# Attention probabilities are transposed by the vector engine in pieces instead of through PSUM, with a new side-step count and a later schedule for values, gate transpose and output

A Trainium2 kernel in raw Bass, reviewed for correctness before it was run.

## The reference

~~~python
import math
import jax, jax.numpy as jnp
from jax import lax
import numpy as np
D_MODEL = 2048
BATCH = 1
SEQ = 256
DEPTH = 2
HEAD_DIM = 128
ATTN_HEADS = 12
ATTN_WIDTH = ATTN_HEADS * HEAD_DIM
DILATION_PATTERNS = ((128, 1), (512, 4), (2048, 16))
ATTN_BLOCK = 128
CONV_WIDTH = 1536
CONV_KERNEL = 3
RET_HEADS = 12
RET_HEAD_DIM = 128
RET_WIDTH = RET_HEADS * RET_HEAD_DIM
RET_CHUNK = 128
ROPE_BASE = 10000.0
NORM_EPS = 1e-6
IN_WIDTHS = (ATTN_WIDTH, ATTN_WIDTH, ATTN_WIDTH, ATTN_WIDTH,
             CONV_WIDTH, CONV_WIDTH, CONV_WIDTH, CONV_WIDTH,
             RET_WIDTH, RET_WIDTH, RET_WIDTH, RET_WIDTH,
             D_MODEL, D_MODEL, D_MODEL)
N_IN = sum(IN_WIDTHS)
kernel_name = "hybrid_dilated_conv_retention_gated_merge"
def rms_norm(x, g):
    xf = x.astype(jnp.float32)
    y = xf * lax.rsqrt(jnp.mean(xf * xf, axis=-1, keepdims=True) + NORM_EPS)
    return (y * g.astype(jnp.float32)).astype(x.dtype)
def dilated_pattern_attn(q, k, v, window, dil):
    B, S, H, E = q.shape
    n = S // dil
    w = window // dil
    blk = math.gcd(n, ATTN_BLOCK)
    nblk = n // blk
    qs = q.reshape(B, nblk, blk, dil, H, E)
    pad = ((0, 0), (w, 0), (0, 0), (0, 0), (0, 0))
    kp = jnp.pad(k.reshape(B, n, dil, H, E), pad)
    vp = jnp.pad(v.reshape(B, n, dil, H, E), pad)
    kidx = (jnp.arange(nblk) * blk)[:, None] + jnp.arange(blk + w)[None, :]
    kb = kp[:, kidx]
    vb = vp[:, kidx]
    qpos = (jnp.arange(nblk) * blk)[:, None] + jnp.arange(blk)[None, :]
    kpos = kidx - w
    dist = qpos[:, :, None] - kpos[:, None, :]
    mask = (kpos[:, None, :] >= 0) & (dist >= 0) & (dist <= w)
    s = jnp.einsum('bnqrhe,bnkrhe->bnrhqk', qs, kb) * (E ** -0.5)
    s = jnp.where(mask[None, :, None, None], s, -jnp.inf)
    m = jnp.max(s, axis=-1)
    p = jnp.exp(s - m[..., None])
    l = jnp.sum(p, axis=-1)
    o = jnp.einsum('bnrhqk,bnkrhe->bnqrhe', p, vb)
    m_t = m.transpose(0, 1, 4, 2, 3)
    l_t = l.transpose(0, 1, 4, 2, 3)
    o = (o / l_t[..., None]).reshape(B, S, H, E)
    lse = (m_t + jnp.log(l_t)).reshape(B, S, H)
    return o, lse
def dilated_mixture_attn(q, k, v):
    q = q.astype(jnp.float32); k = k.astype(jnp.float32); v = v.astype(jnp.float32)
    outs, lses = [], []
    for window, dil in DILATION_PATTERNS:
        o, lse = dilated_pattern_attn(q, k, v, window, dil)
        outs.append(o); lses.append(lse)
    alpha = jax.nn.softmax(jnp.stack(lses, 0), axis=0)
    return jnp.einsum('gbsh,gbshe->bshe', alpha, jnp.stack(outs, 0))
def causal_short_conv(u, w, b):
    K = w.shape[0]
    S = u.shape[1]
    up = jnp.pad(u, ((0, 0), (K - 1, 0), (0, 0)))
    y = b + w[K - 1] * u
    for j in range(K - 1):
        y = y + w[j] * up[:, j:j + S]
    return y
def rotary(x, pos):
    half = x.shape[-1] // 2
    inv_freq = ROPE_BASE ** (-jnp.arange(half, dtype=jnp.float32) / half)
    ang = pos[:, None] * inv_freq[None, :]
    cos = jnp.cos(ang)[None, :, None, :]
    sin = jnp.sin(ang)[None, :, None, :]
    x1, x2 = x[..., :half], x[..., half:]
    return jnp.concatenate([x1 * cos - x2 * sin, x1 * sin + x2 * cos], axis=-1)
def retention(q, k, v):
    B, S, H, E = q.shape
    C = RET_CHUNK
    nc = S // C
    pos = jnp.arange(S, dtype=jnp.float32)
    q = rotary(q.astype(jnp.float32), pos)
    k = rotary(k.astype(jnp.float32), pos) * (E ** -0.5)
    v = v.astype(jnp.float32)
    log_gamma = jnp.log1p(-jnp.exp2(-5.0 - jnp.arange(H, dtype=jnp.float32)))
    idx = jnp.arange(C, dtype=jnp.float32)
    rel = idx[:, None] - idx[None, :]
    decay_mask = jnp.where(rel[None] >= 0,
                           jnp.exp(jnp.maximum(rel, 0.0)[None] * log_gamma[:, None, None]), 0.0)
    q_decay = jnp.exp((idx + 1.0)[None, :] * log_gamma[:, None])[None, :, :, None]
    k_decay = jnp.exp((C - 1.0 - idx)[None, :] * log_gamma[:, None])[None, :, :, None]
    chunk_decay = jnp.exp(C * log_gamma)[None, :, None, None]
    def chunks(t):
        return t.reshape(B, nc, C, H, E).transpose(1, 0, 3, 2, 4)
    def step(state, inp):
        qi, ki, vi = inp
        inner = jnp.einsum('bhqe,bhke->bhqk', qi, ki) * decay_mask[None]
        o = jnp.einsum('bhqk,bhke->bhqe', inner, vi) \
            + jnp.einsum('bhqe,bhef->bhqf', qi, state) * q_decay
        state = state * chunk_decay + jnp.einsum('bhke,bhkf->bhef', ki * k_decay, vi)
        return state, o
    state0 = jnp.zeros((B, H, E, E), jnp.float32)
    _, o = lax.scan(step, state0, (chunks(q), chunks(k), chunks(v)))
    o = o.transpose(1, 0, 3, 2, 4).reshape(B, S, H, E)
    return o * lax.rsqrt(jnp.mean(o * o, axis=-1, keepdims=True) + NORM_EPS)
def hybrid_layer(x, pre_g, post_g, w_in, conv_w, conv_b, w_branch_a, w_branch_c, w_branch_r, w_out):
    B, S, _ = x.shape
    h = rms_norm(x, pre_g)
    proj = h @ w_in
    cuts, acc = [], 0
    for wdt in IN_WIDTHS[:-1]:
        acc += wdt
        cuts.append(acc)
    (q_a, k_a, v_a, z_a, u_c, b_c, c_c, z_c,
     q_r, k_r, v_r, z_r, g_a, g_c, g_r) = jnp.split(proj, cuts, axis=-1)
    ah = lambda t: t.reshape(B, S, ATTN_HEADS, HEAD_DIM)
    o_a = dilated_mixture_attn(ah(q_a), ah(k_a), ah(v_a)).reshape(B, S, ATTN_WIDTH).astype(x.dtype)
    o_a = o_a * jax.nn.silu(z_a)
    o_c = b_c * causal_short_conv(c_c * u_c, conv_w, conv_b) * jax.nn.silu(z_c)
    rh = lambda t: t.reshape(B, S, RET_HEADS, RET_HEAD_DIM)
    o_r = retention(rh(q_r), rh(k_r), rh(v_r)).reshape(B, S, RET_WIDTH).astype(x.dtype)
    o_r = o_r * jax.nn.silu(z_r)
    merged = (jax.nn.sigmoid(g_a) * (o_a @ w_branch_a)
              + jax.nn.sigmoid(g_c) * (o_c @ w_branch_c)
              + jax.nn.sigmoid(g_r) * (o_r @ w_branch_r))
    y = merged @ w_out
    return x + rms_norm(y, post_g)
def setup_inputs(seed: int = 0) -> dict:
    key = jax.random.key(seed)
    ks = jax.random.split(key, 11)
    f32 = jnp.float32
    x = jax.random.normal(ks[0], (BATCH, SEQ, D_MODEL), f32)
    pre_norm_g = 1.0 + 0.1 * jax.random.normal(ks[1], (DEPTH, D_MODEL), f32)
    post_norm_g = 1.0 + 0.1 * jax.random.normal(ks[2], (DEPTH, D_MODEL), f32)
    w_in = jax.random.normal(ks[3], (DEPTH, D_MODEL, N_IN), f32) * (D_MODEL ** -0.5)
    conv_w = jax.random.normal(ks[4], (DEPTH, CONV_KERNEL, CONV_WIDTH), f32) * (CONV_KERNEL ** -0.5)
    conv_b = 0.02 * jax.random.normal(ks[5], (DEPTH, CONV_WIDTH), f32)
    w_branch_a = jax.random.normal(ks[6], (DEPTH, ATTN_WIDTH, D_MODEL), f32) * (ATTN_WIDTH ** -0.5)
    w_branch_c = jax.random.normal(ks[7], (DEPTH, CONV_WIDTH, D_MODEL), f32) * (CONV_WIDTH ** -0.5)
    w_branch_r = jax.random.normal(ks[8], (DEPTH, RET_WIDTH, D_MODEL), f32) * (RET_WIDTH ** -0.5)
    w_out = jax.random.normal(ks[9], (DEPTH, D_MODEL, D_MODEL), f32) * (D_MODEL ** -0.5)
    return {"x": x, "pre_norm_g": pre_norm_g, "post_norm_g": post_norm_g, "w_in": w_in,
            "conv_w": conv_w, "conv_b": conv_b, "w_branch_a": w_branch_a,
            "w_branch_c": w_branch_c, "w_branch_r": w_branch_r, "w_out": w_out}
def reference(x, pre_norm_g, post_norm_g, w_in, conv_w, conv_b, w_branch_a, w_branch_c, w_branch_r, w_out):
    for layer in range(DEPTH):
        x = hybrid_layer(x, pre_norm_g[layer], post_norm_g[layer], w_in[layer],
                         conv_w[layer], conv_b[layer], w_branch_a[layer],
                         w_branch_c[layer], w_branch_r[layer], w_out[layer])
    return x
_drawn_inputs = setup_inputs
def setup_inputs(seed=0):
    import zlib
    import numpy as np
    out = dict(_drawn_inputs(seed))
    spreads = {}
    factors = {'conv_b': 3.398}
    for name, (base, spread) in spreads.items():
        noise = np.random.default_rng([zlib.crc32(name.encode()), seed]).standard_normal(out[name].shape)
        drawn = base * np.exp(spread * noise) if base else spread * noise
        out[name] = __import__('jax').numpy.asarray(drawn.astype(out[name].dtype))
    for name, factor in factors.items():
        out[name] = (out[name] * factor).astype(out[name].dtype)
    return out
~~~

## The kernel before

This version passed the check below.

Parts that the change does not touch are left out, as marked.

~~~python
import math
from contextlib import ExitStack
import numpy as np
import concourse.bass as bass
from concourse import mybir
F32 = mybir.dt.float32
F32R = mybir.dt.float32r
ALU = mybir.AluOpType
ACT = mybir.ActivationFunctionType
AX_X = mybir.AxisListType.X
P = 128
DEPTH = 2
D_MODEL = 2048
SEQ = 256
TILES = SEQ // P
WIDTH = 1536
HEADS = WIDTH // P
DILATIONS = ((128, 1), (512, 4), (2048, 16))
ROPE_BASE = 10000.0
EPS = 1e-6
COLS = 512
HPB = COLS // P
GROUPS = WIDTH // COLS
OUT_BLOCKS = D_MODEL // COLS
KT = D_MODEL // P
KT_MIX = WIDTH // P
CHUNK = 4
HALF = 2
RAW_SLOTS = 4
SPLIT_SLOTS = 4
SIDE_BANKS = 4
MIXERS = ("attention", "conv", "retention")
SECTION = {"attention": {"q": 0, "k": 1, "v": 2, "z": 3},
           "conv": {"u": 4, "b": 5, "c": 6, "z": 7},
           "retention": {"q": 8, "k": 9, "v": 10, "z": 11}}
ROLES = {"attention": "vqkz", "conv": "ucbz", "retention": "vqkz"}
GATES_AT = 12 * GROUPS
STEPS = {"attention": HPB + HPB + HPB // 2,
         "conv": 0,
         "retention": HPB + HPB // 2}
X_STEPS = TILES * KT // HPB
MERGE_STEPS = TILES * OUT_BLOCKS
CONST_PARTS = (("ident", P), ("log_count", 3 * P), ("causal", 3 * P), ("cos", TILES * 64),
               ("sin", TILES * 64), ("neg_sin", TILES * 64), ("gamma_q", TILES * HEADS),
               ("gamma_v", TILES * HEADS))
CONST_AT, CONST_COLS = {}, 0
for _name, _n in CONST_PARTS:
    CONST_AT[_name] = (CONST_COLS, CONST_COLS + _n)
    CONST_COLS += _n
PARAM_COLS = KT + 4 * KT_MIX
# ... lines 51 to 64 left out
BLOCKS = layer_blocks()
NBLOCKS = len(BLOCKS)
FIRST_HALF = [0]
for _b in BLOCKS:
    FIRST_HALF.append(FIRST_HALF[-1] + _b[2] // HALF)
HALVES = FIRST_HALF[-1]
CHUNKS = HALVES * HALF // CHUNK
BLOCK_OF = [n for n, _b in enumerate(BLOCKS) for _ in range(_b[2] // HALF)]
PER_BLOCK_GROUP = len(ROLES["attention"])
MIXER_BLOCKS = PER_BLOCK_GROUP * GROUPS + 2 * OUT_BLOCKS
AHEAD = SPLIT_SLOTS
def split_before(j):
    return [0] if j == 0 else [2 * j - 1, 2 * j]
X_HALVES = 2 * OUT_BLOCKS - 1
EARLY = SPLIT_SLOTS
LAST = NBLOCKS - 1
X_ORDER = ((0, 0), (0, 1), (1, 0), (1, 1), (0, 2), (1, 2), (0, 3), (1, 3))
XT_PARTS = ((0, 2), (2, 4), (4, 8), (8, 12), (12, 16))
# ... lines 83 to 90 left out
SIDE_STEPS = MERGE_STEP0 + MERGE_STEPS
assert NBLOCKS % 2 == 0 and SIDE_STEPS % SIDE_BANKS == 0
assert HALVES % SPLIT_SLOTS == 0 and CHUNKS % RAW_SLOTS == 0
B = KT // HALF
SQ = 32
QUADS = P // SQ
TURNS = ((0, 3), (3, 6), (6, 9), (9, 12), (12, 14), (14, 16))
def due(table, offset=0):
    out = {}
    for mixer, whats in table.items():
        for g in range(GROUPS):
            for what, at in whats:
                out.setdefault(FIRST_HALF[first_block(mixer, g)] + at + offset, []).append((what, mixer, g))
    return out
def pieces(what, at):
    return [(what + str(i), at + i) for i in range(len(TURNS))]
PE_DUE = due({
    "attention": [("scores", 4 * B), ("probs", 4 * B + 5), ("values", 4 * B + 7)],
    "conv": [],
    "retention": [("scores", 3 * B + 7), ("values", 4 * B + 3)]})
ACT_DUE = due({
    "attention": [("exp", 4 * B + 1), ("probs", 4 * B + 5), ("out", 5 * B + 5)],
    "conv": [("out", 4 * B + 6)],
    "retention": [("square", 4 * B + 3), ("out", 5 * B + 3)]}, AHEAD)
DVE_DUE = due({
    "attention": pieces("q", 2 * B) + pieces("k", 3 * B) + [("scores", 4 * B), ("sums", 4 * B + 4),
                 ("values", 4 * B + 7)] + pieces("z", 5 * B) + [("out", 5 * B + 6)],
    "conv": pieces("prod", 2 * B) + [("conv0", 2 * B + 6), ("conv1", 2 * B + 7), ("conv2", 3 * B),
             ("gate", 4 * B)] + pieces("z", 4 * B + 1) + [("product", 4 * B + 6), ("out", 4 * B + 7)],
    "retention": pieces("q", 2 * B) + pieces("k", 3 * B) + [("scores", 3 * B + 7), ("values", 4 * B + 3),
                  ("norm", 4 * B + 4), ("gate", 4 * B + 5)] + pieces("z", 4 * B + 6) + [("out", 5 * B + 4)]}, AHEAD)
EVICT_DUE = {FIRST_HALF[n + 1] - 1 + AHEAD: n for n in range(NBLOCKS - 1)}
VALUES_LATE = 1
for _n in [first_block("attention", g) for g in range(1, GROUPS)] + [first_block("conv", 0)]:
    EVICT_DUE[FIRST_HALF[_n + 1] - 1 + AHEAD + VALUES_LATE] = EVICT_DUE.pop(FIRST_HALF[_n + 1] - 1 + AHEAD)
SQUARES_FROM = B
EVICT_DUE[SQUARES_FROM + OUT_BLOCKS + 2] = EVICT_DUE.pop(FIRST_HALF[1] - 1 + AHEAD)
MERGE_BLOCK0 = first_block("retention", GROUPS) + OUT_BLOCKS
MERGE_DUE = {FIRST_HALF[MERGE_BLOCK0 + j + 1] + 2: j for j in range(OUT_BLOCKS)}
MERGE_DRAIN_DUE = {h + AHEAD: j for h, j in MERGE_DUE.items()}
RESIDUAL_DUE = FIRST_HALF[MERGE_BLOCK0 + OUT_BLOCKS] + AHEAD + 1
def build(nc, x, xT, w_in, w_attention, w_conv, w_retention, w_out, post_g, params, consts, out):
    weights = {
        "w_in": w_in.rearrange("l (k p) n -> p (l k) n", p=P),
        "attention": w_attention.rearrange("l (k p) n -> p (l k) n", p=P),
        "conv": w_conv.rearrange("l (k p) n -> p (l k) n", p=P),
        "retention": w_retention.rearrange("l (k p) n -> p (l k) n", p=P),
        "w_out": w_out.rearrange("l (k p) n -> p (l k) n", p=P),
# ... lines 139 to 141 left out
    with ExitStack() as ctx:
        def sb(name, shape, dt=F32):
            return ctx.enter_context(nc.sbuf_tensor(name, shape, dt))
        def sem(name):
            return ctx.enter_context(nc.semaphore(name))
# ... lines 147 to 169 left out
        ps = [ctx.enter_context(nc.psum_tensor(f"ps{i}", [P, COLS], F32)) for i in range(8)]
# ... lines 171 to 219 left out
        rotated = sem("rotated")
        maxes = sem("maxes")
        neg_max_ready = sem("neg_max_ready")
        exp_ready = sem("exp_ready")
        inv_ready = sem("inv_ready")
        conv_steps = sem("conv_steps")
        conv_gated = sem("conv_gated")
        out_trail = sem("out_trail")
        conv_product = sem("conv_product")
        q_turned = sem("q_turned")
        k_turned = sem("k_turned")
        prod_turned = sem("prod_turned")
        z_turned = sem("z_turned")
        o_squared = sem("o_squared")
        o_ssq_ready = sem("o_ssq_ready")
        o_mean = sem("o_mean")
        o_rstd_ready = sem("o_rstd_ready")
        ret_gated = sem("ret_gated")
        out_lead = sem("out_lead")
        merged_ready = sem("merged_ready")
        y_squared = sem("y_squared")
        y_sum_ready = sem("y_sum_ready")
        y_rstd_ready = sem("y_rstd_ready")
        residual_out = sem("residual_out")
        output_out = sem("output_out")
# ... lines 245 to 256 left out
        def step_no(l, m):
            return l * SIDE_STEPS + m - X_STEPS
        def step_ready(l, m):
            return side_ready, step_no(l, m) + 1
        def step_drained(l, m):
            return drained[m % SIDE_BANKS], step_no(l, m) // SIDE_BANKS + 2
        def side_bank_free(l, m):
            return drained[m % SIDE_BANKS], step_no(l, m) // SIDE_BANKS + 1
        def x_no(t, j):
            return X_ORDER.index((t, j))
        def x_added(l, t, j):
            return x_new[j], (l - 1) * TILES + t + 1
        def y_in_place(l, t, j):
            n = LAST - OUT_BLOCKS + 1 + j
            return evicted[n % 2], l * (TILES * NBLOCKS // 2) + TILES * (n // 2 + 1) + t + 1
        def count(semaphore, per_layer):
            return lambda l, n: (semaphore, l * per_layer + n)
        group_no = {(m, g): GROUPS * i + g for i, m in enumerate(MIXERS) for g in range(GROUPS)}
        sig_tiles = count(sig_ready, TILES * 3 * GROUPS)
        rotated_tiles = count(rotated, 2 * TILES * GROUPS)
        lead_steps = count(out_lead, TILES * 3 * GROUPS + MERGE_STEPS)
        merged_tiles = count(merged_ready, 2 * TILES * OUT_BLOCKS)
        def turned(l, what, mixer, g):
            if what == "prod":
                return prod_turned, len(TURNS) * (l * GROUPS + g + 1)
            if what == "z":
                return z_turned, len(TURNS) * (l * 3 * GROUPS + group_no[mixer, g] + 1)
            i = GROUPS * (mixer == "retention") + g
            return {"q": q_turned, "k": k_turned}[what], len(TURNS) * (l * 2 * GROUPS + i + 1)
        def lead_no(mixer, g, t):
            return TILES * group_no[mixer, g] + t + 1
        def merge_lead_no(j, t):
            return TILES * 3 * GROUPS + TILES * j + t + 1
        def bank(n, t):
            return ps[2 * (n % 2) + t]
        def side(m):
            return ps[4 + m % SIDE_BANKS]
        def tok(t):
            return slice(t * P, (t + 1) * P)
        def head(h):
            return slice(h * P, (h + 1) * P)
        def out_source(mixer, t):
            return heads4(work2[:, t, :]) if mixer == "conv" else qT[:, :, tok(t)]
        def heads4(ap):
            return ap.rearrange("p (h c) -> p h c", h=HPB)
        block = ctx.enter_context(nc.Block())
        @block.sync
        def _(sp):
            def xT_load(part):
                a, b = XT_PARTS[part]
                sp.dma_start(xT_sb[:, a:b, :], xT[:, a:b, :]).then_inc(xT_in[part], 16)
            def raw_load(l, name, tiles, col, c, a, b, i, done):
                sp.dma_start(
                    raw[:, i % RAW_SLOTS, a * COLS:b * COLS].rearrange("p (k n) -> p k n", k=b - a),
                    weights[name][:, l * tiles + c * CHUNK + a:l * tiles + c * CHUNK + b, col:col + COLS],
                ).then_inc(done, 16)
            for l in range(DEPTH):
                for n, (name, col, tiles, _what) in enumerate(BLOCKS):
                    for c in range(tiles // CHUNK):
                        i = FIRST_HALF[n] * HALF // CHUNK + c
                        if l == 0 and i == 0:
                            raw_load(l, name, tiles, col, c, 0, HALF, i, first_in)
                            xT_load(1)
# ... lines 320 to 339 left out
        def _(pool):
            def wait(semaphore, value):
                pool.wait_ge(semaphore, value)
                pool.sem_inc(pool_passed, 1)
            def rstd(src, mean_sem, mean_value, dst, width, n):
                pool.tensor_scalar(dst, src, 1.0 / width, EPS, ALU.mult, ALU.add).then_inc(mean_sem, 1)
                pool.wait_ge(mean_sem, mean_value)
                return pool.tensor_tensor(dst, dst, exponent[:, 0:n], ALU.pow)
# ... lines 348 to 352 left out
            pool.wait_ge(half_done, SPLIT_SLOTS + 2)
            pool.dma_start(cst[:, :], consts).then_inc(tables_in, 16)
            for l in range(DEPTH):
                for j in range(OUT_BLOCKS if l else 0):
# ... lines 357 to 371 left out
        def _(pe):
            def transposes(l, m, sources):
                pe.wait_ge(*side_bank_free(l, m))
                for i, s in enumerate(sources):
                    last = pe.transpose(side(m)[:, head(i)], s, ident)
                last.then_inc(side_ready, 1)
            def side_steps(l, what, mixer, g):
                m = step0(mixer, g)
                n0 = first_block(mixer, g)
                if what == "scores":
                    pe.wait_ge(*turned(l, "q", mixer, g))
                    pe.wait_ge(*turned(l, "k", mixer, g))
                    for h in range(HPB):
                        s = m + h
                        pe.wait_ge(*side_bank_free(l, s))
                        if mixer == "attention":
                            pe.matmul(side(s)[:, 0:P], qT[:, h, 0:P], kT[:, h, 0:P], start=True, stop=True)
                            pe.matmul(side(s)[:, P:3 * P], qT[:, h, P:SEQ], kT[:, h, :],
                                      start=True, stop=True).then_inc(side_ready, 1)
                        else:
                            pe.matmul(side(s)[:, 0:SEQ], kT[:, h, 0:P], qT[:, h, :], start=True, stop=True)
                            pe.matmul(side(s)[:, SEQ:3 * P], kT[:, h, P:SEQ], qT[:, h, P:SEQ],
                                      start=True, stop=True).then_inc(side_ready, 1)
                elif what == "probs":
                    pe.wait_ge(tables_in, 16)
                    for h in range(HPB):
                        s = m + HPB + h
                        pe.wait_ge(exp_ready, l * (HPB * GROUPS) + (HPB * g + h + 1))
                        pe.wait_ge(*side_bank_free(l, s))
                        for i in range(3):
                            last = pe.transpose(side(s)[:, head(i)], probs[:, h, head(i)], ident)
                        last.then_inc(side_ready, 1)
                elif what == "values":
                    pe.wait_ge(*moved_out(l, n0))
                    s0 = m + STEPS[mixer] - HPB // 2
                    for i in range(HPB):
                        pe.wait_ge(*step_drained(l, s0 - HPB + i))
                    for i in range(HPB // 2):
                        pe.wait_ge(*side_bank_free(l, s0 + i))
                        for hh in range(2):
                            h = 2 * i + hh
                            o = side(s0 + i)[:, 2 * hh * P:(2 * hh + 2) * P]
                            pe.matmul(o[:, 0:P], probsT[:, h, 0:P], v_sb[:, 0, head(h)], start=True, stop=True)
                            pe.matmul(o[:, P:2 * P], probsT[:, h, P:2 * P], v_sb[:, 0, head(h)],
                                      start=True, stop=False)
                            last = pe.matmul(o[:, P:2 * P], probsT[:, h, 2 * P:3 * P], v_sb[:, 1, head(h)],
                                             start=False, stop=True)
                        last.then_inc(side_ready, 1)
            def wait_stationary(l, n, k, tiles):
                kind, mixer, _role, j = BLOCKS[n][3]
                if n == 0 and l == 0:
                    pe.wait_ge(xT_trail, k + 1)
                elif n == 0 and k % HPB == 0:
                    for t in tiles:
                        pe.wait_ge(*step_drained(l, x_no(t, k // HPB)))
                elif kind == "branch" and j == 0 and k == 0:
                    done = TILES * GROUPS * (MIXERS.index(mixer) + 1)
                    pe.wait_ge(out_trail, l * (TILES * GROUPS * len(MIXERS)) + done)
                elif kind == "out" and j == 0 and k % HPB == 0:
                    for t in range(TILES):
                        pe.wait_ge(*step_drained(l, MERGE_STEP0 + TILES * (k // HPB) + t))
            def multiply(l, h, tiles=(0, 1)):
                n = BLOCK_OF[h]
# ... lines 435 to 458 left out
                if tiles[-1] == TILES - 1:
                    last.then_inc(half_done, 1)
                elif h == HALVES - 1:
                    last.then_inc(early_done, 1)
            def x_step(l, t, j):
                pe.wait_ge(*x_added(l, t, j))
                transposes(l, x_no(t, j), [gates[:, t, head(HPB * j + i)] for i in range(HPB)])
            for l in range(DEPTH):
                for h in range(HALVES - EARLY):
                    if l > 0 and h < EARLY:
                        continue
                    multiply(l, h)
                    for what, mixer, g in PE_DUE.get(h, []):
                        side_steps(l, what, mixer, g)
                    if h in MERGE_DUE:
                        j = MERGE_DUE[h]
                        pe.wait_ge(*merged_tiles(l, TILES * (OUT_BLOCKS + j + 1)))
                        for t in range(TILES):
                            transposes(l, MERGE_STEP0 + TILES * j + t,
                                       [merged[:, t, head(HPB * j + i)] for i in range(HPB)])
                for h in range(HALVES - EARLY, HALVES):
                    multiply(l, h, (0,))
                if l + 1 == DEPTH:
                    for h in range(HALVES - EARLY, HALVES):
                        multiply(l, h, (1,))
                    continue
                multiply(l, HALVES - 4, (1,))
                multiply(l, HALVES - 3, (1,))
                x_step(l + 1, 0, 0)
                multiply(l, HALVES - 2, (1,))
# ... lines 489 to 500 left out
        def _(act):
            def split_lead(l, h):
# ... lines 503 to 507 left out
                act.activation(w_lead[:, h % SPLIT_SLOTS, :], raw[:, i % RAW_SLOTS, part:part + HALF * COLS],
                               ACT.Copy).then_inc(lead_ready, 1)
            def evict(l, n):
                kind, mixer, role, j = BLOCKS[n][3]
                if n == 0:
                    act.wait_ge(x_rstd_ready, l + 1)
                if kind == "mix":
                    copy_to = {("attention", "v"): v_sb, ("attention", "q"): q_sb, ("attention", "k"): k_sb,
                               ("conv", "u"): v_sb, ("conv", "b"): k_sb}.get((mixer, role))
                    if copy_to is not None:
                        act.wait_ge(*done_block(l, n))
                        before = {("attention", "v"): j - 1, ("conv", "u"): GROUPS - 1 if j == 0 else -1}.get((mixer, role), -1)
                        if before >= 0:
                            act.wait_ge(*step_ready(l, step0("attention", before + 1) - 1))
                        for t in range(TILES):
                            act.activation(copy_to[:, t, :], bank(n, t)[:, :], ACT.Copy,
# ... lines 524 to 541 left out
            def square_y(l, n, t):
                j = BLOCKS[n][3][3]
                act.activation(z_sb[:, t, :], bank(n, t)[:, :], ACT.Square, scale=D_MODEL ** -0.5,
                               accum_out=y_ssq[t][:, j:j + 1]).then_inc(y_squared, 1)
            def lead_of_step(l, s, dst):
                act.wait_ge(*step_ready(l, s))
                act.activation(dst, heads4(side(s)[:, :]), ACT.Copy).then_inc(out_lead, 1)
            def side_work(l, what, mixer, g):
                m = step0(mixer, g)
                if what == "exp":
                    act.wait_ge(neg_max_ready, l * GROUPS + (g + 1))
                    for h in range(HPB):
                        for t, cols in ((0, slice(0, P)), (1, slice(P, 3 * P))):
                            c = TILES * h + t
                            last = act.activation(probs[:, h, cols], probs[:, h, cols], ACT.Exp,
                                                  bias=neg_max[:, c:c + 1], accum_out=row_sum[:, c:c + 1])
                        last.then_inc(exp_ready, 1)
                elif what == "probs":
                    for h in range(HPB):
                        s = m + HPB + h
                        act.wait_ge(*step_ready(l, s))
                        act.activation(probsT[:, h, :], side(s)[:, 0:3 * P], ACT.Copy).then_inc(drained[s % SIDE_BANKS], 1)
                elif what == "square":
                    s0 = m + STEPS[mixer] - HPB // 2
                    for i in range(HPB // 2):
                        act.wait_ge(*step_drained(l, s0 + i))
                    act.activation(q_sb[:, :, :].rearrange("p a c -> p (a c)"),
                                   ret_o.rearrange("p h t e -> p (h t e)"), ACT.Square).then_inc(o_squared, 1)
                elif what == "out":
                    if mixer != "conv":
                        act.wait_ge(*turned(l, "z", mixer, g))
                    for t in range(TILES):
                        dst = oT_lead[:, HPB * g:HPB * (g + 1), tok(t)]
                        if mixer == "conv":
                            act.wait_ge(conv_product, l * (TILES * GROUPS) + TILES * g + t + 1)
                        act.activation(dst, out_source(mixer, t), ACT.Copy).then_inc(out_lead, 1)
            def x_lead_of(l, t, j):
                m = x_no(t, j)
                act.wait_ge(*step_ready(l, m))
                for i in range(HPB):
                    k = HPB * j + i
                    last = act.activation(hT_lead[:, k, tok(t)], side(m)[:, head(i)], ACT.Copy,
                                          scale=pre_gain(l, k))
                last.then_inc(x_lead, 1)
            def xT_lead_of(k):
                for part, (a, _b) in enumerate(XT_PARTS):
# ... lines 588 to 596 left out
            for l in range(DEPTH):
                if l == 0:
                    for k in range(HALF):
# ... lines 600 to 602 left out
                        act.activation(w_lead[:, 0, k * COLS:(k + 1) * COLS], raw[:, 0, k * COLS:(k + 1) * COLS],
                                       ACT.Copy).then_inc(lead_ready if k == HALF - 1 else first_lead, 1)
                    for h in range(1, X_HALVES):
                        for k in range(HALF * h, HALF * (h + 1)):
# ... lines 607 to 630 left out
                for h in range(X_HALVES, HALVES + AHEAD):
# ... lines 632 to 648 left out
                    if h == RESIDUAL_DUE:
# ... lines 650 to 653 left out
                        for j in range(OUT_BLOCKS):
                            cols = slice(COLS * j, COLS * (j + 1))
                            act.dma_start(gates[:, :, cols], rows[:, :, cols]).then_inc(residual_in[j], 16)
                    if h in MERGE_DRAIN_DUE:
                        j = MERGE_DRAIN_DUE[h]
# ... lines 659 to 669 left out
        def _(dve):
# ... lines 671 to 677 left out
            def rotate(l, n, g, role):
                dst = q_sb if role == "q" else k_sb
                dve.wait_ge(*done_block(l, n))
                for t in range(TILES):
# ... lines 682 to 695 left out
                    dve.wait_ge(evicted[n % 2], l * (TILES * NBLOCKS // 2) + (TILES * (n // 2 + 1) + t + 1))
                    dve.tensor_tensor(dst[:, t, :], work2[:, 0, :], work2[:, 1, :], ALU.add).then_inc(rotated, 1)
            def evict(l, n):
                kind, mixer, role, j = BLOCKS[n][3]
                if n == 0:
                    dve.wait_ge(x_rstd_ready, l + 1)
                    dve.wait_ge(tables_in, 16)
                if kind == "mix" and role == "z":
                    for t in range(TILES):
                        dve.wait_ge(*sig_tiles(l, TILES * group_no[mixer, j] + t + 1))
                        dve.scalar_tensor_tensor(z_sb[:, t, :], bank(n, t)[:, :], x_rstd[:, t:t + 1],
                                                 z_sb[:, t, :], ALU.mult, ALU.mult).then_inc(evicted[n % 2], 1)
                elif kind == "mix" and mixer == "retention" and role in "qk":
                    rotate(l, n, j, role)
# ... lines 710 to 735 left out
                elif kind == "out":
                    if j == 0:
                        dve.wait_ge(*step_ready(l, MERGE_STEP0 + MERGE_STEPS - 1))
                        dve.wait_ge(post_gain_in, l * 16 + 16)
                    for t in range(TILES):
# ... lines 741 to 745 left out
                dve.tensor_tensor(merged[:, t, cols], bank(n, t)[:, :], post_gain[:, cols],
                                  ALU.mult).then_inc(evicted[n % 2], 1)
            def mean_y(l, t):
                dve.wait_ge(y_squared, l * (TILES * OUT_BLOCKS) + TILES * (OUT_BLOCKS - 1) + t + 1)
                dve.tensor_reduce(y_sum[:, t:t + 1], y_ssq[t], AX_X, ALU.add).then_inc(y_sum_ready, 1)
            def trail_of_step(l, s, lead_count, lead, dst):
                dve.wait_ge(*lead_steps(l, lead_count))
                dve.tensor_tensor(dst, heads4(side(s)[:, :]), lead.bitcast(F32),
                                  ALU.subtract).then_inc(drained[s % SIDE_BANKS], 1)
            def side_work(l, what, mixer, g):
                m = step0(mixer, g)
                n0 = first_block(mixer, g)
                if what[:-1] in ("q", "k", "prod", "z"):
                    turn(l, what[:-1], mixer, g, int(what[-1]))
                elif what == "scores":
                    for h in range(HPB):
                        s = m + h
                        dve.wait_ge(*step_ready(l, s))
                        if mixer == "attention":
                            dve.scalar_tensor_tensor(probs[:, h, :], side(s)[:, 0:3 * P], P ** -0.5,
                                                     const("log_count"), ALU.mult, ALU.add).then_inc(drained[s % SIDE_BANKS], 1)
                        else:
                            dve.tensor_tensor(probsT[:, h, :], side(s)[:, 0:3 * P], const("causal"),
                                              ALU.mult).then_inc(drained[s % SIDE_BANKS], 1)
                    if mixer == "attention":
                        for h in range(HPB):
                            dve.wait_ge(*step_drained(l, m + h))
                            dve.tensor_reduce(neg_max[:, TILES * h:TILES * h + 1], probs[:, h, 0:P], AX_X,
                                              ALU.max, negate=True)
                            last = dve.tensor_reduce(neg_max[:, TILES * h + 1:TILES * h + 2],
                                                     probs[:, h, P:3 * P], AX_X, ALU.max, negate=True)
                        last.then_inc(neg_max_ready, 1)
                elif what == "sums":
                    dve.wait_ge(exp_ready, l * (HPB * GROUPS) + HPB * (g + 1))
                    dve.reciprocal(row_inv, row_sum).then_inc(inv_ready, 1)
                elif what == "values" and mixer == "attention":
# ... lines 782 to 784 left out
                    for i in range(HPB // 2):
                        dve.wait_ge(*step_ready(l, s0 + i))
                        for hh in range(2):
                            for t in range(TILES):
                                h = 2 * i + hh
                                last = dve.scalar_tensor_tensor(
                                    z_sb[:, t, head(h)], side(s0 + i)[:, head(2 * hh + t)],
                                    row_inv[:, TILES * h + t:TILES * h + t + 1], z_sb[:, t, head(h)],
                                    ALU.mult, ALU.mult)
                        last.then_inc(drained[(s0 + i) % SIDE_BANKS], 1)
                elif what == "values":
                    s0 = m + STEPS[mixer] - HPB // 2
                    for i in range(HPB // 2):
                        h = HPB * g + 2 * i
                        gq = gamma_q[:, h:h + 2, :].unsqueeze(3).to_broadcast((P, 2, TILES, P))
                        dve.wait_ge(*step_ready(l, s0 + i))
                        dve.tensor_tensor(ret_o[:, 2 * i:2 * i + 2, :, :],
                                          side(s0 + i)[:, :].rearrange("p (h t e) -> p h t e", h=2, t=TILES), gq,
                                          ALU.mult).then_inc(drained[(s0 + i) % SIDE_BANKS], 1)
                elif what == "norm":
                    dve.wait_ge(o_squared, l * GROUPS + (g + 1))
                    dve.tensor_reduce(o_ssq, q_sb[:, :, :].rearrange("p a (b e) -> p (a b) e", e=P), AX_X,
                                      ALU.add).then_inc(o_ssq_ready, 1)
                elif what == "gate" and mixer == "retention":
                    dve.wait_ge(o_rstd_ready, l * GROUPS + (g + 1))
                    dve.wait_ge(*moved_out(l, n0 + 3))
                    for h in range(HPB):
                        for t in range(TILES):
                            last = dve.scalar_tensor_tensor(
                                z_sb[:, t, head(h)], ret_o[:, h, t, :],
                                o_rstd[:, TILES * h + t:TILES * h + t + 1], z_sb[:, t, head(h)],
                                ALU.mult, ALU.mult)
                    last.then_inc(ret_gated, 1)
                elif what == "gate":
                    dve.wait_ge(*moved_out(l, n0 + 2))
# ... lines 820 to 823 left out
                elif what in ("conv0", "conv1", "conv2"):
                    i = int(what[-1])
                    if i == 0:
                        dve.wait_ge(*turned(l, "prod", mixer, g))
                    for c in range(HPB):
                        ch = HPB * g + c
# ... lines 830 to 834 left out
                        else:
                            dve.wait_ge(conv_steps, l * (3 * HPB * GROUPS) + (HPB * (3 * g + i - 1) + c + 1))
                            dve.scalar_tensor_tensor(kT[:, c, :], src, w, kT[:, c, :], ALU.mult,
                                                     ALU.add).then_inc(conv_steps, 1)
                elif what == "product":
                    dve.wait_ge(*turned(l, "z", mixer, g))
                    dve.wait_ge(conv_steps, l * (3 * HPB * GROUPS) + 3 * HPB * (g + 1))
                    for t in range(TILES):
                        dve.tensor_tensor(heads4(work2[:, t, :]), qT[:, :, tok(t)], kT[:, :, tok(t)],
                                          ALU.mult).then_inc(conv_product, 1)
                elif what == "out":
                    for t in range(TILES):
                        lead = oT_lead[:, HPB * g:HPB * (g + 1), tok(t)]
                        dst = oT_trail[:, HPB * g:HPB * (g + 1), tok(t)]
                        dve.wait_ge(*lead_steps(l, lead_no(mixer, g, t)))
                        dve.tensor_tensor(dst, out_source(mixer, t), lead.bitcast(F32),
                                          ALU.subtract).then_inc(out_trail, 1)
            def turn(l, what, mixer, g, piece):
                n0 = first_block(mixer, g)
                src = {"q": q_sb, "k": k_sb, "prod": q_sb, "z": z_sb}[what]
                if what == "prod":
                    dst, done = prodT[:, :, 2:], prod_turned
                else:
                    dst, done = {"q": (qT, q_turned), "k": (kT, k_turned), "z": (qT, z_turned)}[what]
                if piece == 0:
                    before = l * 3 * GROUPS + group_no[mixer, g]
                    if before > 0:
                        dve.wait_ge(out_trail, TILES * before)
                    if what == "z" and mixer == "attention":
                        for i in range(HPB // 2):
                            dve.wait_ge(*step_drained(l, step0(mixer, g) + STEPS[mixer] - HPB // 2 + i))
                    elif what == "z" and mixer == "conv":
                        dve.wait_ge(conv_gated, l * (TILES * GROUPS) + TILES * (g + 1))
                    elif what == "z":
                        dve.wait_ge(ret_gated, l * GROUPS + (g + 1))
                    elif mixer == "retention":
                        dve.wait_ge(*rotated_tiles(l, TILES * (2 * g + "qk".index(what) + 1)))
                    else:
                        dve.wait_ge(*moved_out(l, n0 + 1 + (what == "k")))
                a, b = TURNS[piece]
                for n in range(a, b):
                    i, j = n // QUADS, n % QUADS
                    rows = src[SQ * i:SQ * (i + 1), :, :].rearrange("p t (h x) -> p t h x", h=HPB)
                    turned_to = dst[SQ * j:SQ * (j + 1), :, :].rearrange("p h (t x) -> p t h x", t=TILES)
                    last = dve.transpose(turned_to[:, :, :, SQ * i:SQ * (i + 1)], rows[:, :, :, SQ * j:SQ * (j + 1)])
                last.then_inc(done, 1)
            def x_trail_of(l, t, j):
                m = x_no(t, j)
                dve.wait_ge(x_lead, (l - 1) * X_STEPS + (m + 1))
                for i in range(HPB):
                    k = HPB * j + i
                    last = dve.scalar_tensor_tensor(hT_trail[:, k, tok(t)], side(m)[:, head(i)],
                                                    pre_gain(l, k), hT_lead[:, k, tok(t)].bitcast(F32),
                                                    ALU.mult, ALU.subtract)
                last.then_inc(drained[m % SIDE_BANKS], 1)
            dve.sem_inc(trail_ready, 2 * RAW_SLOTS)
            dve.sem_inc(half_done, SPLIT_SLOTS)
            for e in evicted:
                dve.sem_inc(e, TILES)
            for d in drained:
                dve.sem_inc(d, 1)
            dve.wait_ge(zeroed, 2 + TILES)
# ... lines 897 to 908 left out
            for l in range(DEPTH):
                if l == 0:
                    for k in range(HALF):
                        xT_trail_of(k)
                        part = slice(k * COLS, (k + 1) * COLS)
                        dve.wait_ge(first_lead if k == 0 else lead_ready, 1)
                        dve.tensor_tensor(w_trail[:, 0, part], raw[:, 0, part], w_lead[:, 0, part].bitcast(F32),
                                          ALU.subtract).then_inc(first_trail if k == 0 else trail_ready, 1)
                    for h in range(1, X_HALVES):
                        for k in range(HALF * h, HALF * (h + 1)):
# ... lines 919 to 995 left out
def kernel(x, pre_norm_g, post_norm_g, w_in, conv_w, conv_b, w_branch_a, w_branch_c, w_branch_r, w_out):
# ... lines 997 to 1012 left out
    aps = [nc.dram_tensor(k, v.shape, mybir.dt.from_np(v.dtype), kind="ExternalInput").ap()
           for k, v in arrays.items()]
    out = nc.dram_tensor("out", (SEQ, D_MODEL), F32, kind="ExternalOutput").ap()
# ... lines 1016 to 1019 left out
~~~

## The change

The change takes the attention probability transposes off the tensor engine and off the scalar engine's PSUM copies. The vector engine now turns `probs` into `probsT` directly in SBUF, as 32×32 blocks in six pieces counted by a new semaphore `probs_turned`. Attention therefore needs six side-bank steps per group instead of ten. The values matmul, the z transpose and the output split move a few halves later to make room, and the transposed z of attention and retention goes into `kT` so that `qT` is free sooner for the next group.

~~~diff
--- before.py
+++ after.py
@@ -34,9 +34,9 @@
            "conv": {"u": 4, "b": 5, "c": 6, "z": 7},
            "retention": {"q": 8, "k": 9, "v": 10, "z": 11}}
 ROLES = {"attention": "vqkz", "conv": "ucbz", "retention": "vqkz"}
 GATES_AT = 12 * GROUPS
-STEPS = {"attention": HPB + HPB + HPB // 2,
+STEPS = {"attention": HPB + HPB // 2,
          "conv": 0,
          "retention": HPB + HPB // 2}
 X_STEPS = TILES * KT // HPB
 MERGE_STEPS = TILES * OUT_BLOCKS
@@ -104,24 +104,24 @@
     return out
 def pieces(what, at):
     return [(what + str(i), at + i) for i in range(len(TURNS))]
 PE_DUE = due({
-    "attention": [("scores", 4 * B), ("probs", 4 * B + 5), ("values", 4 * B + 7)],
+    "attention": [("scores", 4 * B), ("values", 5 * B + 2)],
     "conv": [],
     "retention": [("scores", 3 * B + 7), ("values", 4 * B + 3)]})
 ACT_DUE = due({
-    "attention": [("exp", 4 * B + 1), ("probs", 4 * B + 5), ("out", 5 * B + 5)],
+    "attention": [("exp", 4 * B + 1), ("out", 6 * B)],
     "conv": [("out", 4 * B + 6)],
     "retention": [("square", 4 * B + 3), ("out", 5 * B + 3)]}, AHEAD)
 DVE_DUE = due({
-    "attention": pieces("q", 2 * B) + pieces("k", 3 * B) + [("scores", 4 * B), ("sums", 4 * B + 4),
-                 ("values", 4 * B + 7)] + pieces("z", 5 * B) + [("out", 5 * B + 6)],
+    "attention": pieces("q", 2 * B) + pieces("k", 3 * B) + [("scores", 4 * B), ("sums", 4 * B + 3)]
+                 + pieces("probs", 4 * B + 4) + [("values", 5 * B + 2)] + pieces("z", 5 * B + 3) + [("out", 6 * B + 1)],
     "conv": pieces("prod", 2 * B) + [("conv0", 2 * B + 6), ("conv1", 2 * B + 7), ("conv2", 3 * B),
              ("gate", 4 * B)] + pieces("z", 4 * B + 1) + [("product", 4 * B + 6), ("out", 4 * B + 7)],
     "retention": pieces("q", 2 * B) + pieces("k", 3 * B) + [("scores", 3 * B + 7), ("values", 4 * B + 3),
                   ("norm", 4 * B + 4), ("gate", 4 * B + 5)] + pieces("z", 4 * B + 6) + [("out", 5 * B + 4)]}, AHEAD)
 EVICT_DUE = {FIRST_HALF[n + 1] - 1 + AHEAD: n for n in range(NBLOCKS - 1)}
-VALUES_LATE = 1
+VALUES_LATE = 3
 for _n in [first_block("attention", g) for g in range(1, GROUPS)] + [first_block("conv", 0)]:
     EVICT_DUE[FIRST_HALF[_n + 1] - 1 + AHEAD + VALUES_LATE] = EVICT_DUE.pop(FIRST_HALF[_n + 1] - 1 + AHEAD)
 SQUARES_FROM = B
 EVICT_DUE[SQUARES_FROM + OUT_BLOCKS + 2] = EVICT_DUE.pop(FIRST_HALF[1] - 1 + AHEAD)
@@ -228,8 +228,9 @@
         conv_product = sem("conv_product")
         q_turned = sem("q_turned")
         k_turned = sem("k_turned")
         prod_turned = sem("prod_turned")
+        probs_turned = sem("probs_turned")
         z_turned = sem("z_turned")
         o_squared = sem("o_squared")
         o_ssq_ready = sem("o_ssq_ready")
         o_mean = sem("o_mean")
@@ -276,8 +277,10 @@
         rotated_tiles = count(rotated, 2 * TILES * GROUPS)
         lead_steps = count(out_lead, TILES * 3 * GROUPS + MERGE_STEPS)
         merged_tiles = count(merged_ready, 2 * TILES * OUT_BLOCKS)
         def turned(l, what, mixer, g):
+            if what == "probs":
+                return probs_turned, len(TURNS) * (l * GROUPS + g + 1)
             if what == "prod":
                 return prod_turned, len(TURNS) * (l * GROUPS + g + 1)
             if what == "z":
                 return z_turned, len(TURNS) * (l * 3 * GROUPS + group_no[mixer, g] + 1)
@@ -295,9 +298,11 @@
             return slice(t * P, (t + 1) * P)
         def head(h):
             return slice(h * P, (h + 1) * P)
         def out_source(mixer, t):
-            return heads4(work2[:, t, :]) if mixer == "conv" else qT[:, :, tok(t)]
+            return heads4(work2[:, t, :]) if mixer == "conv" else zT(mixer)[:, :, tok(t)]
+        def zT(mixer):
+            return qT if mixer == "conv" else kT
         def heads4(ap):
             return ap.rearrange("p (h c) -> p h c", h=HPB)
         block = ctx.enter_context(nc.Block())
         @block.sync
@@ -391,22 +396,16 @@
                         else:
                             pe.matmul(side(s)[:, 0:SEQ], kT[:, h, 0:P], qT[:, h, :], start=True, stop=True)
                             pe.matmul(side(s)[:, SEQ:3 * P], kT[:, h, P:SEQ], qT[:, h, P:SEQ],
                                       start=True, stop=True).then_inc(side_ready, 1)
-                elif what == "probs":
-                    pe.wait_ge(tables_in, 16)
-                    for h in range(HPB):
-                        s = m + HPB + h
-                        pe.wait_ge(exp_ready, l * (HPB * GROUPS) + (HPB * g + h + 1))
-                        pe.wait_ge(*side_bank_free(l, s))
-                        for i in range(3):
-                            last = pe.transpose(side(s)[:, head(i)], probs[:, h, head(i)], ident)
-                        last.then_inc(side_ready, 1)
                 elif what == "values":
                     pe.wait_ge(*moved_out(l, n0))
                     s0 = m + STEPS[mixer] - HPB // 2
-                    for i in range(HPB):
-                        pe.wait_ge(*step_drained(l, s0 - HPB + i))
+                    if mixer == "attention":
+                        pe.wait_ge(*turned(l, "probs", mixer, g))
+                    else:
+                        for i in range(HPB):
+                            pe.wait_ge(*step_drained(l, s0 - HPB + i))
                     for i in range(HPB // 2):
                         pe.wait_ge(*side_bank_free(l, s0 + i))
                         for hh in range(2):
                             h = 2 * i + hh
@@ -472,8 +471,9 @@
                         side_steps(l, what, mixer, g)
                     if h in MERGE_DUE:
                         j = MERGE_DUE[h]
                         pe.wait_ge(*merged_tiles(l, TILES * (OUT_BLOCKS + j + 1)))
+                        pe.wait_ge(tables_in, 16)
                         for t in range(TILES):
                             transposes(l, MERGE_STEP0 + TILES * j + t,
                                        [merged[:, t, head(HPB * j + i)] for i in range(HPB)])
                 for h in range(HALVES - EARLY, HALVES):
@@ -555,13 +555,8 @@
                             c = TILES * h + t
                             last = act.activation(probs[:, h, cols], probs[:, h, cols], ACT.Exp,
                                                   bias=neg_max[:, c:c + 1], accum_out=row_sum[:, c:c + 1])
                         last.then_inc(exp_ready, 1)
-                elif what == "probs":
-                    for h in range(HPB):
-                        s = m + HPB + h
-                        act.wait_ge(*step_ready(l, s))
-                        act.activation(probsT[:, h, :], side(s)[:, 0:3 * P], ACT.Copy).then_inc(drained[s % SIDE_BANKS], 1)
                 elif what == "square":
                     s0 = m + STEPS[mixer] - HPB // 2
                     for i in range(HPB // 2):
                         act.wait_ge(*step_drained(l, s0 + i))
@@ -754,9 +749,9 @@
                                   ALU.subtract).then_inc(drained[s % SIDE_BANKS], 1)
             def side_work(l, what, mixer, g):
                 m = step0(mixer, g)
                 n0 = first_block(mixer, g)
-                if what[:-1] in ("q", "k", "prod", "z"):
+                if what[:-1] in ("q", "k", "prod", "probs", "z"):
                     turn(l, what[:-1], mixer, g, int(what[-1]))
                 elif what == "scores":
                     for h in range(HPB):
                         s = m + h
@@ -850,18 +845,22 @@
                         dve.tensor_tensor(dst, out_source(mixer, t), lead.bitcast(F32),
                                           ALU.subtract).then_inc(out_trail, 1)
             def turn(l, what, mixer, g, piece):
                 n0 = first_block(mixer, g)
-                src = {"q": q_sb, "k": k_sb, "prod": q_sb, "z": z_sb}[what]
-                if what == "prod":
+                src = {"q": q_sb, "k": k_sb, "prod": q_sb, "z": z_sb, "probs": probs}[what]
+                if what == "probs":
+                    dst, done = probsT, probs_turned
+                elif what == "prod":
                     dst, done = prodT[:, :, 2:], prod_turned
                 else:
-                    dst, done = {"q": (qT, q_turned), "k": (kT, k_turned), "z": (qT, z_turned)}[what]
+                    dst, done = {"q": (qT, q_turned), "k": (kT, k_turned), "z": (zT(mixer), z_turned)}[what]
                 if piece == 0:
                     before = l * 3 * GROUPS + group_no[mixer, g]
                     if before > 0:
                         dve.wait_ge(out_trail, TILES * before)
-                    if what == "z" and mixer == "attention":
+                    if what == "probs":
+                        dve.wait_ge(exp_ready, l * (HPB * GROUPS) + HPB * (g + 1))
+                    elif what == "z" and mixer == "attention":
                         for i in range(HPB // 2):
                             dve.wait_ge(*step_drained(l, step0(mixer, g) + STEPS[mixer] - HPB // 2 + i))
                     elif what == "z" and mixer == "conv":
                         dve.wait_ge(conv_gated, l * (TILES * GROUPS) + TILES * (g + 1))
@@ -873,10 +872,14 @@
                         dve.wait_ge(*moved_out(l, n0 + 1 + (what == "k")))
                 a, b = TURNS[piece]
                 for n in range(a, b):
                     i, j = n // QUADS, n % QUADS
-                    rows = src[SQ * i:SQ * (i + 1), :, :].rearrange("p t (h x) -> p t h x", h=HPB)
-                    turned_to = dst[SQ * j:SQ * (j + 1), :, :].rearrange("p h (t x) -> p t h x", t=TILES)
+                    if what == "probs":
+                        rows = src[SQ * i:SQ * (i + 1), :, :].rearrange("p h (c x) -> p h c x", c=3)
+                        turned_to = dst[SQ * j:SQ * (j + 1), :, :].rearrange("p h (c x) -> p h c x", c=3)
+                    else:
+                        rows = src[SQ * i:SQ * (i + 1), :, :].rearrange("p t (h x) -> p t h x", h=HPB)
+                        turned_to = dst[SQ * j:SQ * (j + 1), :, :].rearrange("p h (t x) -> p t h x", t=TILES)
                     last = dve.transpose(turned_to[:, :, :, SQ * i:SQ * (i + 1)], rows[:, :, :, SQ * j:SQ * (j + 1)])
                 last.then_inc(done, 1)
             def x_trail_of(l, t, j):
                 m = x_no(t, j)
~~~

## The check

The check is the build for the chip, then a run in the instruction-level simulator with its race detector on. The run must end, and the outputs must be finite and agree with the reference within bounds. The ways it can end:

A. it passes
B. a data race: two accesses to the same memory (SBUF, PSUM or DRAM) that nothing orders, a PSUM bank conflict among them
C. a semaphore race: a wait that different increments can meet, or an increment or clear that is not ordered with a wait and can change what the wait sees
D. deadlock or hang: instructions wait on each other for ever, whether the build finds the cycle, the simulator stops, or the run times out
E. NaN or inf turns up in an output or on the way
F. wrong values: finite, but they differ from the reference by more than the check allows
G. a read of memory that was never written or still holds another tile's data, or an access out of bounds
H. the build refuses the kernel: no space, an operand or instruction that the hardware rules do not allow, or a check of the builder such as low-precision accumulation
I. the chip stops the program with an error

## The review, before the run

**Side-bank counts: safe.** `STEPS["attention"]` falls from 10 to 6, so a layer has 8 + 3·6 + 3·6 + 8 = 52 steps. That is divisible by `SIDE_BANKS`, so `m % SIDE_BANKS` still matches `step_no`. The tensor engine still issues steps in order: attention scores at 4B, values at 5B+2, with B = 8.

**probs and probsT: safe.** The turn waits for `exp_ready` at `HPB * (g + 1)`, which covers all four heads. The tensor engine waits for `turned(l, "probs", ...)`, six increments per group, matching six pieces. The old `probsT` was read by the previous values matmuls, and the vector engine has already waited for their `step_ready` in its own `values` work.

**Transpose indexing: safe.** For `probs`, the slices of `rows` and `turned_to` that are transposed are both [32, 4, 3, 32], with block (i, j) going to (j, i). This matches the old per-128-column transposes and has the same number of dimensions as the q/k form.

**v_sb: safe.** With `VALUES_LATE = 3`, block 4 is evicted at index 39 + 4 + 3 = 46. It waits for values of group 0, issued at tensor-engine half 42. Bank reuse comes at half 48, so there is no cycle.

**Probs against values: safe.** Pieces run at vector indices 40 to 45 for group 0. The tensor engine needs them after half 42, and vector index 45 needs only half 41 finished.

**kT as z target: safe for data.** The scores matmuls that read `kT` were observed through `step_ready` before z is turned. The next k turn is at index 60.

**ident: safe.** The `tables_in` wait moved to the merge transposes, the remaining visible user of `ident` in layer 0.

**Vector-engine program order: the least trusted place.** The attention groups follow one another every four blocks of 8 halves, so group g+1 starts 32 halves after group g. Indices for group 0, with `AHEAD` = 4 added:

- z pieces: 5B+3 = 43, so 47 to 52.
- out: 6B+1 = 49, so 53.

For group 1, `pieces("q", 2 * B)` falls at 32 + 16 + 4 = 52 to 57, so q0 of group 1 is at index 52.

In `turn`, every piece 0, q included, still executes:

`before = l * 3 * GROUPS + group_no[mixer, g]`
`dve.wait_ge(out_trail, TILES * before)`

For attention group 1 in layer 0, `before` is 1, so q0 waits for `out_trail >= 2`. The only increments of `out_trail` are in the vector engine's own `out` work, `ALU.subtract).then_inc(out_trail, 1)`, twice per group. Those for group 0 sit at index 53, behind the wait at index 52 in the same instruction stream. At that point `out_trail` is 0.

At index 52 the list holds z5 of group 0 and then q0 of group 1. The engine finishes z5 and then stops on a value that only its own later instruction can supply. In the old schedule out was at 5B+6+4 = 50 and q0 at 52, so the wait was already met.

Moving z to `kT` removes the data reason for q to wait for that output, but the wait itself was not relaxed. Once the vector engine stops, no further `w_trail` halves are produced. The tensor engine then starves, and the scalar engine follows on `half_done`.

No unordered access stands out before index 52. The omitted lines could matter if they primed `out_trail`. The branch wait `l * (TILES * GROUPS * len(MIXERS)) + done` uses exact totals, which argues against priming.

Chances: A 4%, B 3%, C 1%, D 88%, E 0%, F 2%, G 1%, H 1%, I 0%.

Forecast: D

## The result

The version deadlocked.

~~~text
DeadlockException: Deadlock detected!
simulate(): machine quiescent with 41 timeline(s) still parked — deadlock:
  core 0 I-150: parked on SemWait { wait: SyncWait { sync_type: semaphore, id: 105, ant_name: Some("trail_ready"), wait_mode: sem_ge_imm, wait_value: Some(62), wait_reg: None }, receive_overhead_ns: 0 }
  core 0 I-15239: parked on SemWait { wait: SyncWait { sync_type: semaphore, id: 106, ant_name: Some("half_done"), wait_mode: sem_ge_imm, wait_value: Some(58), wait_reg: None }, receive_overhead_ns: 8 }
  core 0 I-15241: parked on DeviceAcquire { device: Engine { engine: Activation, component: WAIT_STAGE }, role: OTHER, parts: DeviceParts { mask: 65535, mode: 0 } }
  core 0 I-1552: parked on SemWait { wait: SyncWait { sync_type: semaphore, id: 158, ant_name: Some("o_ssq_ready"), wait_mode: sem_ge_imm, wait_value: Some(1), wait_reg: None }, receive_overhead_ns: 8 }
  core 0 I-18253: parked on SemWait { wait: SyncWait { sync_type: semaphore, id: 150, ant_name: Some("out_trail"), wait_mode: sem_ge_imm, wait_value: Some(2), wait_reg: None }, receive_overhead_ns: 11 }
  core 0 I-2365: parked on DeviceAcquire { device: Engine { engine: PE, component: WAIT_STAGE }, role: OTHER, parts: DeviceParts { mask: 65535, mode: 0 } }
  core 0 I-2365: parked on SemWait { wait: SyncWait { sync_type: semaphore, id: 105, ant_name: Some("trail_ready"), wait_mode: sem_ge_imm, wait_value: Some(62), wait_reg: None }, receive_overhead_ns: 29 }
  core 0 I-2366: parked on DeviceAcquire { device: Engine { engine: PE, component: WAIT_STAGE }, role: OTHER, parts: DeviceParts { mask: 65535, mode: 0 } }
  core 0 I-2367: parked on DeviceAcquire { device: Engine { engine: PE, component: WAIT_STAGE }, role: OTHER, parts: DeviceParts { mask: 65535, mode: 0 } }
  core 0 I-2368: parked on DeviceAcquire { device: Engine { engine: PE, component: WAIT_STAGE }, role: OTHER, parts: DeviceParts { mask: 65535, mode: 0 } }
  core 0 I-2369: parked on DeviceAcquire { device: Engine { engine: PE, component: WAIT_STAGE }, role: OTHER, parts: DeviceParts { mask: 65535, mode: 0 } }
  core 0 I-2370: parked on DeviceAcquire { device: Engine { engine: PE, component: WAIT_STAGE }, role: OTHER, parts: DeviceParts { mask: 65535, mode: 0 } }
  core 0 I-2371: parked on DeviceAcquire { device: Engine { engine: PE, component: WAIT_STAGE }, role: OTHER, parts: DeviceParts { mask: 65535, mode: 0 } }
  core 0 I-2372: parked on DeviceAcquire { device: Engine { engine: PE, component: WAIT_STAGE }, role: OTHER, parts: DeviceParts { mask: 65535, mode: 0 } }
[cut]
~~~

## The repair

A later version passed the same check. Against the failing version:

~~~diff
--- before.py
+++ after.py
@@ -848,19 +848,19 @@
                 n0 = first_block(mixer, g)
                 src = {"q": q_sb, "k": k_sb, "prod": q_sb, "z": z_sb, "probs": probs}[what]
                 if what == "probs":
                     dst, done = probsT, probs_turned
                 elif what == "prod":
                     dst, done = prodT[:, :, 2:], prod_turned
                 else:
                     dst, done = {"q": (qT, q_turned), "k": (kT, k_turned), "z": (zT(mixer), z_turned)}[what]
                 if piece == 0:
-                    before = l * 3 * GROUPS + group_no[mixer, g]
+                    before = l * 3 * GROUPS + group_no[mixer, 0 if what == "q" else g]
                     if before > 0:
                         dve.wait_ge(out_trail, TILES * before)
                     if what == "probs":
                         dve.wait_ge(exp_ready, l * (HPB * GROUPS) + HPB * (g + 1))
                     elif what == "z" and mixer == "attention":
                         for i in range(HPB // 2):
                             dve.wait_ge(*step_drained(l, step0(mixer, g) + STEPS[mixer] - HPB // 2 + i))
                     elif what == "z" and mixer == "conv":
                         dve.wait_ge(conv_gated, l * (TILES * GROUPS) + TILES * (g + 1))
~~~

## Why

The fault lies between two things. One is a wait that the change left alone, in piece 0 of every `turn`:

`before = l * 3 * GROUPS + group_no[mixer, g]`
`dve.wait_ge(out_trail, TILES * before)`

The other is the new place of the attention output, `[("out", 6 * B + 1)]`, which stood at `5 * B + 6` before. With B = 8 and `AHEAD` = 4 the output of attention group 0 moves from vector index 50 to index 53. The q pieces of group 1 stay at `2 * B`. With group 1 starting at half 32, q0 is at 32 + 16 + 4 = 52.

Code order on the vector engine is now as follows.

- Index 52: z5 of group 0, then q0 of group 1. `due` appends group 0's entries first.
- Index 53: `out` of group 0, which holds the increments `ALU.subtract).then_inc(out_trail, 1)`, once per token tile.

For group 1 in layer 0, `before` is 1, so q0 waits for `out_trail` to reach 2. The two increments it needs come later in the same instruction stream. The waiter stands in front of its own supplier, and no other engine increments `out_trail` in the printed code.

The dump agrees. I-18253 is parked on `out_trail` with `wait_value: Some(2)`. That value fits `TILES * before` only for attention group 1 in layer 0. Among that group's piece 0 waits, only q0 comes before `out` of group 0, since k0 is at index 60.

The rest are casualties. `trail_ready` starts at `2 * RAW_SLOTS` = 8 and, on the printed lines, seems to rise once per half. Then 62 = 8 + 54 asks for the trail of half 53, which fits a vector engine stopped at index 52. I-2365, tied to PE by the dump, waits for that value, and so does I-150. `half_done` starts at 4, so 58 asks for half 53 to be multiplied. I-15239 waits there, with I-15241 queued for Activation. I-1552 waits for `o_ssq_ready` from retention work that was never reached.

The repair is one line: `group_no[mixer, 0 if what == "q" else g]`. For attention q in layer 0, `before` becomes 0 and the wait goes. In later layers it asks only for the previous layers' outputs. The same collision one group later, q0 of group 2 at 84 against `out` of group 1 at 85, goes as well.

This is a cure. The failing version had already moved the z of attention and retention to `kT` through `zT`, so `out` of the previous group no longer reads `qT`. The other readers of `qT` in that group are its scores matmuls, and the vector engine has waited for their `step_ready` in its own `scores` work. The k turns keep the full wait, and it now covers the reads of `kT` by `out`; a version without it is not run.

For retention, q0 now asks for all attention and conv outputs instead of the previous retention group's. That part was not needed for this hang: retention `out` at `5 * B + 4` already falls at relative index 48, ahead of the next q0 at 52. No other line changed.

The body of `layer_blocks` and most of the vector main loop are left out. The spacing of 32 halves and the order of split and side work within one index are therefore inferred, though the 62 and 58 fit them. Moving `out` earlier instead is not run.

## On a chip

Yes, it would hang there too: the vector engine would wait on a semaphore that only its own later instruction raises, and the other engines would starve behind it. This rests on the code's program order and on the Trainium skill's page "Debugging Trainium Hangs", which lists an unsatisfiable set of semaphore waits as a cause of kernel hangs; no chip run is shown.

## The review in hindsight

The review was right in letter and cause. The deciding step was to put both ends of one semaphore on one engine's timeline: "The only increments of `out_trail` are in the vector engine's own `out` work", at index 53, "behind the wait at index 52 in the same instruction stream". It also compared the old index, 50, which shows why the previous version passed.

It named the value 2 that the dump prints at I-18253, and it foresaw the order of casualties: no more `w_trail` halves, then the tensor engine, then the scalar engine on `half_done`. Its remark that moving z to `kT` removes the data reason for the wait is what the repair rests on.

It took the spacing of 32 halves between attention groups from code that is left out; the parked values 62 and 58 support it. No real flaw shows.

## What to carry to other kernels

When a schedule table moves a producer later, list every wait on the semaphore it raises and compare slots with real numbers, above all where waiter and producer run on the same in-order engine. There, a wait placed before an increment that it cannot be met without will never be met. When a change gives a value another buffer, revisit the waits that guarded the old one: here the q wait of attention group 1 had lost its data reason and hung the kernel, while the k wait now stands before the buffer that `out` reads.
